# A change to a kernel

A Trainium2 kernel in raw Bass. Each change is traced through the code before it is run; then its result is given, and at the end why.

## The inputs

From the reference program:

~~~python
D_MODEL = 1024
BATCH = 1
SEQ = 128
DEPTH = 2
DEC_BATCH = 1
DEC_SEQ = 2048
PAST_LEN = 256
GRID_W = 64
N_MIXERS = 2
N_ATTN_LAYERS = (DEPTH + 1) // 2
N_MLSTM_LAYERS = DEPTH // 2
HEAD_DIM = 64
N_HEADS = D_MODEL // HEAD_DIM
N_KV_HEADS = N_HEADS // 4
GROUP = N_HEADS // N_KV_HEADS
WINDOW = 128
QBLK = 128
KWIN = QBLK + 2 * WINDOW
ROPE_BASE = 10000.0
ATTN_Q_DIM = N_HEADS * HEAD_DIM
ATTN_KV_DIM = N_KV_HEADS * HEAD_DIM
ATTN_IN_DIM = 2 * ATTN_Q_DIM + 2 * ATTN_KV_DIM
M_HEADS = 8
M_HD = D_MODEL // M_HEADS
M_DIM = M_HEADS * M_HD
M_CHUNK = 64
M_IN_DIM = 5 * M_DIM + 4 * M_HEADS
EPS = 1e-6
kernel_name = 'hybrid_dit_swa_mlstm_step'
_drawn_inputs = setup_inputs
def setup_inputs(seed: int = 0) -> dict:
    key = jax.random.key(seed)
    ks = jax.random.split(key, 24)
    def nrm(k, shape, s):
        return s * jax.random.normal(k, shape, dtype=jnp.float32)
    D = D_MODEL
    i_bias = nrm(ks[19], (N_MLSTM_LAYERS, 2, M_HEADS), 0.1)
    f_bias = 3.0 + nrm(ks[20], (N_MLSTM_LAYERS, 2, M_HEADS), 0.5)
    b_gates = jnp.stack([i_bias[:, 0], f_bias[:, 0], i_bias[:, 1], f_bias[:, 1]], axis=1).reshape(N_MLSTM_LAYERS, 4 * M_HEADS)
    return {
        'x_prompt': nrm(ks[0], (BATCH, SEQ, D), 1.0),
        'x_sample': nrm(ks[1], (DEC_BATCH, DEC_SEQ, D), 1.0),
        'cache_k': nrm(ks[2], (DEC_BATCH, N_ATTN_LAYERS, PAST_LEN, N_KV_HEADS, HEAD_DIM), 1.0),
        'cache_v': nrm(ks[3], (DEC_BATCH, N_ATTN_LAYERS, PAST_LEN, N_KV_HEADS, HEAD_DIM), 1.0),
        'state_C': nrm(ks[4], (DEC_BATCH, N_MLSTM_LAYERS, 2, M_HEADS, M_HD, M_HD), 0.5),
        'state_n': nrm(ks[5], (DEC_BATCH, N_MLSTM_LAYERS, 2, M_HEADS, M_HD), 0.5),
        'state_m': nrm(ks[6], (DEC_BATCH, N_MLSTM_LAYERS, 2, M_HEADS), 0.5),
        'c': nrm(ks[7], (DEC_BATCH, D), 1.0),
        'c_ctx': nrm(ks[8], (D,), 1.0),
        'attn_norm_w': 1.0 + nrm(ks[9], (N_ATTN_LAYERS, D), 0.02),
        'attn_ada_w': nrm(ks[10], (N_ATTN_LAYERS, D, 3 * D), 0.5 * D ** -0.5),
        'attn_ada_b': nrm(ks[11], (N_ATTN_LAYERS, 3 * D), 0.02),
        'attn_w_in': nrm(ks[12], (N_ATTN_LAYERS, D, ATTN_IN_DIM), D ** -0.5),
        'attn_sink': nrm(ks[13], (N_ATTN_LAYERS, N_HEADS), 0.5),
        'attn_w_out': nrm(ks[14], (N_ATTN_LAYERS, ATTN_Q_DIM, D), ATTN_Q_DIM ** -0.5),
        'mlstm_norm_w': 1.0 + nrm(ks[15], (N_MLSTM_LAYERS, D), 0.02),
        'mlstm_ada_w': nrm(ks[16], (N_MLSTM_LAYERS, D, 3 * D), 0.5 * D ** -0.5),
        'mlstm_ada_b': nrm(ks[17], (N_MLSTM_LAYERS, 3 * D), 0.02),
        'mlstm_w_in': nrm(ks[18], (N_MLSTM_LAYERS, D, M_IN_DIM), D ** -0.5),
        'mlstm_b_gates': b_gates,
        'mlstm_w_out': nrm(ks[21], (N_MLSTM_LAYERS, M_DIM, D), M_DIM ** -0.5),
        'final_norm_w': 1.0 + nrm(ks[22], (D,), 0.02),
    }
def setup_inputs(seed=0):
    import zlib
    import numpy as np
    out = dict(_drawn_inputs(seed))
    spreads = {}
    factors = {'state_m': 11.548,
     'attn_norm_w': 2.898,
     'attn_sink': 64.0,
     'final_norm_w': 21.443,
     'cache_k': 8.0,
     'cache_v': 8.0,
     'state_C': 3.294,
     'state_n': 3.922}
    for name, (base, spread) in spreads.items():
        noise = np.random.default_rng([zlib.crc32(name.encode()), seed]).standard_normal(out[name].shape)
        drawn = base * np.exp(spread * noise) if base else spread * noise
        out[name] = __import__('jax').numpy.asarray(drawn.astype(out[name].dtype))
    for name, factor in factors.items():
        out[name] = (out[name] * factor).astype(out[name].dtype)
    return out
~~~

## The kernel

This version passes the check below. Parts that the changes do not touch are left out, as marked.

~~~python
import math
from contextlib import ExitStack
import concourse.bass as bass
from concourse import mybir
F32 = mybir.dt.float32
F32R = mybir.dt.float32r
BF16 = mybir.dt.bfloat16
ALU = mybir.AluOpType
ACT = mybir.ActivationFunctionType
AX = mybir.AxisListType
ds = bass.ds
P = 128
# ... lines 13 to 15 left out
NS = SAMPLE // P
CTX = NS
NT = NS + 1
T = NT * P
PAST = 256
HD = 64
# ... lines 22 to 28 left out
NG = len(GROUPS)
# ... lines 30 to 34 left out
VTILES = KCOLS // P
# ... lines 36 to 52 left out
def at(n):
    return n + 1
class Shelf:
    def __init__(self, nc, base):
        self.nc, self.at = nc, base
# ... lines 58 to 63 left out
def first_stage(E, take, s_first_lo):
    nc = E.nc
    sem = lambda n: E.semaphore(n)
# ... lines 67 to 108 left out
    def sync(sp):
        for n in range(12):
# ... lines 111 to 127 left out
            if n == 7:
                for c0, src in attn_kv_columns(E, 0):
                    sp.dma_start(raw[:, :, c0:c0 + HD], src).then_inc(s_raw, 16)
# ... lines 131 to 136 left out
    def gpsimd(pool):
        def diagonal(n):
# ... lines 139 to 142 left out
            pool.tensor_scalar(diag[n % 2][:, :], E.ident[:, :], rs[:, n:n + 1], None, ALU.mult).then_inc(s_diag, 1)
# ... lines 144 to 158 left out
    def scalar(act):
        with nc.allow_non_contiguous_dma(reason="short vectors"):
            act.dma_start(cnd[:, 0, :], E.a["c"].rearrange("a (p k) -> p (a k)", k=KT)).then_inc(s_cond, 16)
            act.dma_start(cnd[:, 1, :], E.a["c_ctx"].rearrange("(p k) -> p k", k=KT)).then_inc(s_cond, 16)
            act.dma_start(E.ident[:, :], E.a["ident"]).then_inc(s_ident, 16)
# ... lines 164 to 201 left out
    def vector(dve):
# ... lines 203 to 212 left out
        dve.tensor_reduce(sel[:, :], E.ident[:, :].rearrange("p (g r) -> p r g", g=4)[:, 0:2, :], AX.X, ALU.add).then_inc(s_sel, 1)
# ... lines 214 to 224 left out
        def gate_row(n):
# ... lines 226 to 230 left out
            cols = slice((n % 6 - 4) * 512, (n % 6 - 3) * 512)
# ... lines 232 to 296 left out
    def turn_of(pe, n):
# ... lines 298 to 304 left out
        for b in range(4):
            at0 = ((c % 2) * 4 + b) * 2
            ins = pe.matmul(modps[c // 2][:, at0:at0 + 2], rows[n % 2][:, b * P:(b + 1) * P], sel[:, :],
                            start=True, stop=True)
        ins.then_inc(s_turned, 1)
    def tensor(pe):
# ... lines 311 to 334 left out
        pe.transpose(vecps[:, 0:48], vecrows, E.ident[0:48, 0:48]).then_inc(s_vec, 1)
# ... lines 336 to 338 left out
        for t in range(2):
            for h in range(NKV):
                ins = pe.transpose(E.bank[4 + t][:, h * P:(h + 1) * P],
                                   ckr[:, t, h, :, :].rearrange("p r d -> p (r d)"), E.ident[:, :])
# ... lines 343 to 368 left out
class Projection:
    def __init__(self, E, ctx, tag, blocks_per_iter, buffers=None):
        nc = E.nc
        self.E, self.B = E, blocks_per_iter
        sb = lambda n, s, d=F32: ctx.enter_context(nc.sbuf_tensor(f"{tag}_{n}", s, d))
        sem = lambda n: E.semaphore(f"{tag}_{n}")
        self.raw, self.hi, self.lo = buffers or (
            sb("w_raw", [P, KT, P]), sb("w_hi", [P, KT, P], F32R), sb("w_lo", [P, KT, P], F32R))
# ... lines 377 to 387 left out
    def pool_hi(self, pool, n, loads):
        pool.wait_ge(self.s_raw, at(loads * 16))
        for half in range(2):
            if half == 0:
# ... lines 392 to 395 left out
            k = slice(4 * half, 4 * half + 4)
            pool.tensor_copy(self.hi[:, k, :], self.raw[:, k, :]).then_inc(self.s_hi, 1)
    def act_hi(self, act, n, loads):
        act.wait_ge(self.s_raw, at(loads * 16))
        for half in range(2):
            if half == 0:
# ... lines 402 to 404 left out
            k = slice(4 * half, 4 * half + 4)
            act.copy(self.hi[:, k, :], self.raw[:, k, :]).then_inc(self.s_hi, 1)
    def dve_lo(self, dve, n, halves=(0, 1)):
        for half in halves:
            dve.wait_ge(self.s_hi, at(n * 2 + half + 1))
            k = slice(4 * half, 4 * half + 4)
# ... lines 411 to 414 left out
    def pe_slices(self, pe, n, g, bank, k0, k1):
        E = self.E
        t0, t1 = GROUPS[g]
        tok = slice(t0 * P, t1 * P)
# ... lines 419 to 429 left out
def attn_kv_columns(E, kv):
    w_in = E.a["attn_w_in"][0].rearrange("(k p) m -> p k m", p=P)
    return [(0, w_in[:, :, ds(kv * HD + 2 * D, HD)]), (HD, w_in[:, :, ds(kv * HD + (2 * D + NKV * HD), HD)])]
def phase_attn(E):
    nc = E.nc
    SWAP = [(p + 16) % 32 for p in range(32)]
    with ExitStack() as ctx:
        sem = lambda n: E.semaphore(n)
        sb = Shelf(nc, E.attn_where)
        split = lambda name, at0, cols: nc.alloc_sbuf_tensor_at(name, [P, cols], F32R, offset=at0)
        k_lo = split("k_lo", sb.at, KREQ)
        kT = sb("kT", [P, KCOLS])
        gT = sb("gT", [P, T])
        vS = sb("vS", [P, VTILES, HD])
        q_lo = split("q_lo", sb.at, SAMPLE)
        qT = sb("qT", [P, T])
        spare = E.arena
        q_hi = split("q_hi", E.arena_at + 3 * 4 * D, SAMPLE)
        cs = [spare[:, 3 + b, :].rearrange("p (a n) -> p a n", a=2) for b in range(2)]
# ... lines 449 to 456 stand in the diff
        negm, rsum, sarg, esink, den, nsk = (stats[:, x, :, :] for x in range(6))
# ... lines 458 to 464 stand in the diff
        s_khi, s_klo, s_qhi, s_qlo = (sem(x) for x in ("keys_hi", "keys_lo", "queries_hi", "queries_lo"))
        (s_shuf, s_cos, s_rope, s_gth, s_release, s_kdup, s_vT, s_vS, s_kvo, s_kvst, s_ckl, s_cvl,
         s_const, s_sin) = (sem(x) for x in (
            "shuffled", "times_cos", "rotated", "gate_tanh", "proj_bank_free", "k_doubled",
            "v_turned", "v_stored", "kv_out_ready", "kv_out_stored", "cached_k_loaded", "cached_v_loaded",
            "sink_loaded", "times_sin"))
        (s_S, s_nk, s_nm, s_p, s_pT, s_pTA, s_pTB, s_pv, s_sarg, s_es, s_den, s_rd, s_rs, s_gr, s_og, s_ogst) = (
            sem(x) for x in ("scores", "head_sinks", "neg_max", "probs", "probs_turned", "probsT_first_ready",
                             "probsT_second_ready", "pv_done", "sink_minus_max", "sink_exp", "denominator", "recip_den", "recip_spread",
                             "gate_over_den", "o_gated", "o_stored"))
        w_in = E.a["attn_w_in"][0].rearrange("(k p) m -> p k m", p=P)
        s_rq, s_rt, s_rw, s_rb, s_scaled = (sem(x) for x in (
            "recip_turned", "recip_copied", "recip_stored", "recip_rows_loaded", "o_scaled"))
        NU = 2 * NT
        E.og_tile = lambda t, j: t[:, :, (NT - 1 - j) * P:(NT - j) * P]
        early_raw = [E.og_tile(E.h_full, n)[:, 0:KT - 1, :] for n in range(2)]
        early_hi, early_lo = ([E.og_tile(t, n) for n in range(2)] for t in (E.h_hi, E.h_lo))
        s_ogl, s_ohi, s_ewhi, s_eogl, s_ewlo = (sem(x) for x in (
            "early_og_loaded", "early_og_hi", "early_w_hi", "early_og_lo", "early_w_lo"))
        E.w_order = (1, 2, 0, 3, 4, 5, 6, 7)
# ... lines 485 to 488 left out
        NB = 5 * NG
# ... lines 490 to 492 left out
        def width(b):
            return P if b == CTX else 4 * P if b in (0, NS - 1) else 5 * P
        def value_tiles(b):
# ... lines 496 to 501 stand in the diff
            return pair[:, first:first + width(w // 2)]
        def window(b):
            if b == 0:
                return bass.AP(tensor=E.wmask[:, :].tensor, offset=0, ap=[[MASK, P], [3 * P, 2], [1, 2 * P]])
            return E.wmask[:, 0:width(b)]
        def keys_part(i):
            if i == NG:
                return slice(0, PAST)
            t0, wl, wc = lat_ctx(i)
            return slice(KLAT + t0, KLAT + t0 + wl)
        queries_part = lambda i: slice(i * 512, i * 512 + 512)
        QPARTS = SAMPLE // 512
        weighted, spread = E.bank[6][:, 0:P], E.bank[6][:, P:2 * P]
# ... lines 515 to 524 left out
        E.count_from_one = count_from_one
        S = first_stage(E, Shelf(nc, E.attn_where), J.s_lo)
        with nc.Block() as block:
            @block.sync
            def _(sp):
# ... lines 530 to 535 left out
                def rotary(kv, m, g):
                    rope = NG * (0, 1, 0, 2)[m] + g
                    t0, wl, wc = lat_ctx(g)
                    b, rows = rope % 2, HD if m == 0 else P
# ... lines 540 to 543 left out
                def recip_rows(kv, sub):
                    i = kv * 2 + sub
                    sp.wait_ge(s_rope, at(kv * ROPES + NG * (2 + sub)))
                    for r in range(QUADS):
# ... lines 548 to 552 left out
                        for hh in range(2):
                            sp.dma_start(shuf[HD * hh:HD * hh + HD, :], E.recip_dram[i, r, hh:hh + 1, :].partition_broadcast(HD)).then_inc(s_rb, 16)
# ... lines 555 to 562 left out
                for kv in range(NKV):
# ... lines 564 to 570 left out
                    with nc.allow_non_contiguous_dma(reason="rows of one head"):
                        sp.dma_start(kT[:, 0:PAST], E.ckt_dram[:, kv * PAST:(kv + 1) * PAST]).then_inc(s_ckl, 16)
                        sp.wait_ge(s_pv, at(kv * (2 * NT)))
                        sp.dma_start(vS[:, 0:2, :], E.cache_v[:, :, kv * HD:(kv + 1) * HD]).then_inc(s_cvl, 16)
# ... lines 575 to 580 left out
                    with nc.allow_non_contiguous_dma(reason="rows of one head"):
                        sp.dma_start(E.new_k[:, kv * HD:(kv + 1) * HD], kvout[:, 0, :]).then_inc(s_kvst, 16)
                        sp.dma_start(E.new_v[:, kv * HD:(kv + 1) * HD], kvout[:, 1, :]).then_inc(s_kvst, 16)
# ... lines 584 to 591 left out
                    if last:
# ... lines 593 to 603 left out
                        sp.wait_ge(s_pT, at(NKV * (2 * NU)))
# ... lines 605 to 613 left out
                sp.wait_ge(s_kvst, at(32 * NKV))
                sp.wait_ge(s_wo, at(48))
            @block.gpsimd
            def _(pool):
                S.gpsimd(pool)
                pool.sem_inc(J.s_hi, 2)
                def head(kv, last):
                    rope = 0
                    for m, kind in enumerate(kinds):
                        if kind == "g":
                            sub = m // 2 - 1
                            bbase = kv * (2 * NT) + sub * NT
                            def sink_less_max(b):
                                pool.wait_ge(s_nm, at(kv * (2 * NU) + sub * NU + 2 * b + 2))
                                pool.wait_ge(s_es, at(bbase + (b - 1 if b >= 2 else 0)))
# ... lines 629 to 631 left out
                            def scale(r):
# ... lines 633 to 635 left out
                                pool.wait_ge(s_og, at(bbase + 4 * r + 4))
# ... lines 637 to 642 left out
                            for b in range(NT):
# ... lines 644 to 647 left out
                                if b >= LONE:
                                    pool.wait_ge(s_rd, at(bbase + b + 1))
                                    pool.wait_ge(s_pv, at(bbase + b))
                                    settle(E, pool)
                                    pool.tensor_copy(rspr[:, :, :], rden[:, b // 4 % 4, :, b % 4].unsqueeze(2).to_broadcast([P, 2, HD])).then_inc(s_rs, 1)
# ... lines 653 to 662 left out
                        rows, dst, off = (HD, kT, KLAT) if kind == "kv" else (P, qT, 0)
# ... lines 664 to 678 left out
            def _(act):
                S.scalar(act)
                act.wait_ge(s_ready, 1)
                for kv in range(NKV):
                    for g in range(NG):
# ... lines 684 to 687 left out
                        if wc:
                            act.wait_ge(s_release, at(kv * (5 * NG) + NG))
                        ins = act.copy(kT[HD:P, KLAT + t0:KLAT + t0 + wl], kT[0:HD, KLAT + t0:KLAT + t0 + wl])
                        if wc:
                            act.copy(kT[HD:P, KREQ:KREQ + P], kT[0:HD, KREQ:KREQ + P]).then_inc(s_kdup, 1)
# ... lines 693 to 697 left out
                        act.copy(k_hi[:, keys_part(g)], kT[:, keys_part(g)]).then_inc(s_khi, 1)
                    act.wait_ge(s_pv, at(kv * (2 * NT)))
                    for r, (a, z) in enumerate(VGROUPS):
                        act.wait_ge(s_vT, at(kv * 4 + r + 1))
                        n_lat = min(z, NS) - a
                        src = E.bank[4 + r][:, 0:(z - a) * HD].rearrange("p (t d) -> p t d", d=HD)
                        if n_lat:
                            ins = act.copy(vS[:, VT_LAT + a:VT_LAT + a + n_lat, :], src[:, 0:n_lat, :])
                        if z > NS:
                            ins = act.copy(vS[:, VT_REQ:VT_REQ + 1, :], src[:, CTX - a:CTX - a + 1, :])
                        ins.then_inc(s_vS, 1)
                    act.wait_ge(s_kvst, at(kv * 32))
                    act.wait_ge(s_vT, at(kv * 4 + 4))
                    act.copy(kvout[:, 0, :], E.bank[7][:, 0:HD]).then_inc(s_kvo, 1)
                    act.copy(kvout[:, 1, :], E.bank[6][:, 0:HD]).then_inc(s_kvo, 1)
                    act.wait_ge(s_ckl, at(kv * 16 + 16))
                    act.copy(k_hi[:, keys_part(NG)], kT[:, keys_part(NG)]).then_inc(s_khi, 1)
                    for sub in range(2):
                        J.act_hi(act, kv * 5 + 2 + 2 * sub, kv * 6 + 4 + 2 * sub)
                        base = kv * (2 * NU) + sub * NU
                        bbase = kv * (2 * NT) + sub * NT
# ... lines 719 to 736 stand in the diff
                            act.wait_ge(s_den, at(bbase + (b - 1 if b >= 2 else 0)))
                            x = prob[w % 4][:, 0:width(b)]
                            act.activation(x, x, ACT.Exp, bias=negm[:, b % 2, hh:hh + 1], scale=-1.0,
                                           accum_out=rsum[:, b % 2, hh:hh + 1]).then_inc(s_p, 1)
                        act.wait_ge(s_rope, at(kv * ROPES + NG * (2 + sub)))
                        for i in range(QPARTS):
                            act.copy(q_hi[:, queries_part(i)], qT[:, queries_part(i)]).then_inc(s_qhi, 1)
                        act.wait_ge(s_pv, at(bbase))
                        for g in range(NG):
                            w = (GROUPS[g][1] - GROUPS[g][0]) * P
                            u = NG * (2 + 2 * sub) + g
                            act.wait_ge(J.s_unit, at(kv * NB + u + 1))
                            act.wait_ge(s_release, at(kv * NB + u - 1))
                            act.activation(gth[g % 2][:, 0:w], unit_bank(2, g)[:, 0:w], ACT.Tanh, scale=0.5).then_inc(s_gth, 1)
# ... lines 751 to 755 left out
                        for s in range(1, NT + 1):
                            if last and s == CTX:
                                act.wait_ge(s_wo, at(16))
                                act.wait_ge(s_S, at(NKV * (2 * NU) - 2))
# ... lines 760 to 766 stand in the diff
                        if last:
                            act.wait_ge(s_S, at(NKV * (2 * NU)))
                            act.wait_ge(s_nm, at(NKV * (2 * NU)))
                            for k in E.w_order[1:3]:
                                act.copy(E.w_hi[:, k, :], spare[:, k, :]).then_inc(s_ewhi, 1)
            @block.vector
            def _(dve):
# ... lines 774 to 777 left out
                def rope_unit(kv, rope, m, rows, dst, off, req, g):
# ... lines 779 to 781 left out
                    dve.wait_ge(J.s_unit, at(kv * NB + NG * m + g + 1))
# ... lines 783 to 794 left out
                def head(kv, last):
# ... lines 796 to 798 left out
                    for m, kind in enumerate(kinds):
                        sub = m // 2 - 1
                        base = kv * (2 * NU) + sub * NU
                        bbase = kv * (2 * NT) + sub * NT
                        def softmax_max(w):
                            b, hh = w // 2, w % 2
                            n = width(b)
                            dve.wait_ge(s_S, at(base + w + 1))
                            dve.wait_ge(s_pT, at(base + (w - 3 if w >= 4 else 0)))
                            dve.wait_ge(s_p, at(base + (2 * b - 2 if b >= 2 else 0)))
                            dve.wait_ge(s_sarg, at(bbase + (b - 1 if b >= 2 else 0)))
                            settle(E, dve)
                            x, y = prob[w % 4][:, 0:n], scores_of(w)
                            if b == 0:
                                x, y = (t.rearrange("p (a n) -> p a n", a=2) for t in (x, y))
                            dve.tensor_tensor_reduce(x, y, window(b),
# ... lines 815 to 828 stand in the diff
                            dve.wait_ge(s_es, at(bbase + b + 1))
                            dve.tensor_tensor(den[:, p, :], rsum[:, p, :], esink[:, p, :], ALU.add).then_inc(s_den, 1)
                            dve.wait_ge(s_den, at(bbase + b + 1))
                            if b == 0:
# ... lines 833 to 837 left out
                        def gate(b):
                            g = gT[:, b * P:(b + 1) * P]
                            dve.wait_ge(s_pv, at(bbase + b + 1))
# ... lines 841 to 844 left out
                            if b < LONE:
                                dve.scalar_tensor_tensor(g, weighted, 0.5, g, ALU.mult, ALU.mult).then_inc(s_og, 1)
# ... lines 847 to 849 left out
                            dve.tensor_tensor(g, weighted, g, ALU.mult).then_inc(s_og, 1)
# ... lines 851 to 858 left out
                        for g in range(NG):
                            t0, t1 = GROUPS[g]
                            w = (t1 - t0) * P
                            tok = slice(t0 * P, t1 * P)
                            if g == NG - 1 and kind != "g":
                                J.dve_lo(dve, kv * 5 + m + 1)
                            if kind == "kv":
                                if g == 0:
                                    dve.wait_ge(s_S, at(kv * (2 * NU)))
                                rope_unit(kv, rope, m, HD, kT, KLAT, KREQ, g)
                                if g == 0:
                                    dve.wait_ge(s_ogst, at(kv * 32))
                                dve.tensor_copy(gT[HD:P, tok], unit_bank(m, g)[HD:P, 0:w]).then_inc(s_release, 1)
# ... lines 872 to 875 left out
                            elif kind == "q":
# ... lines 877 to 879 left out
                                if lat_ctx(g)[2]:
                                    ins.then_inc(s_release, 1)
                                else:
                                    dve.wait_ge(s_cos, at(kv * ROPES + rope + 1))
                                    dve.sem_inc(s_release, 1)
# ... lines 885 to 887 left out
                            else:
# ... lines 889 to 902 left out
                                dve.scalar_tensor_tensor(gT[:, tok], gth[g % 2][:, 0:w], 1.0, unit_bank(m, g)[:, 0:w],
                                                         ALU.add, ALU.mult).then_inc(s_release, 1)
                        if kind != "g":
                            continue
                        for s in range(1, NT + 2):
                            if 2 <= s < NT:
# ... lines 909 to 915 stand in the diff
                            if s in (6, 8) and not (last and m == 4):
                                J.dve_lo(dve, kv * 5 + m + 1, (s // 2 - 3,))
                            if s in (11, NT - 1) and last and m == 4:
                                n = s // CTX
# ... lines 920 to 922 left out
                            if s >= NT and last and m == 4:
                                k, c = E.w_order[0], slice((s - NT) * 512, (s - NT) * 512 + 512)
# ... lines 925 to 934 left out
            def _(pe):
                def unit(kv, m, g, k0=0, k1=KT):
                    sub = m // 2 - 1
                    if k0 > 0:
                        pass
                    elif kinds[m] == "g":
# ... lines 941 to 947 stand in the diff
                        elif g == 3:
                            pe.wait_ge(s_release, at(kv * NB + NG * m + 1))
                        elif g == 4 and sub == 1:
                            pe.wait_ge(s_og, at(kv * (2 * NT) + NT))
                    elif m != 1 and g < 4:
                        pe.wait_ge(s_nm, at(kv * (2 * NU) + (NU if m == 3 else 0) - (2 if g < 2 and (kv or m) else 0)))
                    else:
                        pe.wait_ge(s_release, at(kv * NB + NG * m + g - 3))
                    J.pe_slices(pe, kv * 5 + m, g, unit_bank(m, g), k0, k1)
                def values_turned(kv):
                    if kv == 0:
                        pe.wait_ge(S.s_ha, NT)
# ... lines 960 to 966 stand in the diff
                        for t in range(a, z):
                            ins = pe.transpose(E.bank[4 + r][:, (t - a) * HD:(t - a + 1) * HD],
                                               gT[HD:P, t * P:(t + 1) * P], E.ident[HD:P, HD:P])
                        ins.then_inc(s_vT, 1)
                def keys_turned(kv):
                    pe.wait_ge(s_kdup, at(kv * NG + NG))
                    pe.transpose(E.bank[7][:, 0:P], kT[:, KREQ:KREQ + P], E.ident[:, :]).then_inc(s_vT, 1)
                def attend(kv, sub, after):
                    m = 2 + 2 * sub
                    base = kv * (2 * NU) + sub * NU
                    bbase = kv * (2 * NT) + sub * NT
                    def scores(b):
                        if b >= 1:
                            pe.wait_ge(s_nm, at(base + 2 * b))
                        rows = [slice(HD * hh, HD * hh + HD) for hh in range(2)]
                        q = [qT[r, b * P:(b + 1) * P] for r in rows]
                        if b == CTX:
                            for hh, r in enumerate(rows):
                                pe.matmul(E.bank[2 * hh + 1][:, 0:P], q[hh], kT[r, KREQ:KREQ + P],
# ... lines 986 to 988 left out
                        t = slice(b * P, (b + 1) * P)
                        parts = ((q_lo, k_hi), (q_hi, k_lo), (q_hi, k_hi))
                        for n, (x, y) in enumerate(parts):
                            for hh, r in enumerate(rows):
                                pe.matmul(E.bank[2 * hh][:, 256:512], x[r, t], y[r, 0:PAST], start=(n == 0), stop=(n == 2))
                        for n, (x, y) in enumerate(parts):
                            for hh, r in enumerate(rows):
                                ins = pe.matmul(E.bank[2 * hh + 1][:, 0:k1 - k0], x[r, t], y[r, k0:k1],
                                                start=(n == 0), stop=(n == 2))
# ... lines 998 to 1012 stand in the diff
                            pe.wait_ge(s_rd, at(bbase + b + 1))
                            pe.transpose(E.bank[6][0:8, P:2 * P], rden[:, b // 4, :, :].rearrange("p h b -> p (h b)"), E.ident[:, :]).then_inc(s_rq, 1)
# ... lines 1015 to 1026 stand in the diff
                        unit(kv, m, g)
                    pe.wait_ge(s_qlo, at((kv * 2 + sub) * QPARTS + QPARTS))
                    pe.wait_ge(s_release, at(kv * NB + NG * m))
                    if sub == 0:
# ... lines 1031 to 1036 left out
                    pe.wait_ge(s_release, at(kv * NB + NG * m + 4))
                    turn(0)
                    for s in range(2, NT + 2):
# ... lines 1040 to 1057 left out
                        if s == 2:
                            pe.wait_ge(s_release, at(kv * NB + NG * m + 5))
# ... lines 1060 to 1062 left out
                def first_tiles(k, og, w, start=False):
                    for n in range(2):
                        for half in range(2):
                            pe.matmul(E.bank[2 * n + half][:, :], og[n][:, k, :], w[:, k, half * 512:half * 512 + 512],
# ... lines 1067 to 1093 left out
                first, second = E.w_order[0:2]
                pe.wait_ge(s_ewhi, at(2))
                first_tiles(second, early_hi, E.w_hi)
                first_tiles(second, early_lo, E.w_hi)
                pe.wait_ge(s_ewlo, at(2))
                first_tiles(first, early_hi, E.w_low)
                pe.wait_ge(s_ewlo, at(3))
                first_tiles(second, early_hi, E.w_low)
def first_output(E, L, take):
    nc = E.nc
    sem = lambda n: E.semaphore(f"{n}_out0")
# ... lines 1105 to 1132 left out
    ybank = [E.PS[:, 0:2, :], E.PS[:, 2:4, :]]
# ... lines 1134 to 1162 left out
    def gpsimd(pool):
# ... lines 1164 to 1170 left out
        def high(n):
# ... lines 1172 to 1175 left out
        for n in range(NT):
# ... lines 1177 to 1182 left out
            if n >= 1:
                high(n - 1)
# ... lines 1185 to 1188 left out
        high(NT - 1)
        pool.wait_ge(s_y, NT)
    def scalar(act):
# ... lines 1192 to 1205 left out
        for k in range(EARLY_W, KT):
            act.copy(w_hi[:, k, :], raw[:, k, :]).then_inc(s_whi, 1)
# ... lines 1208 to 1225 left out
    def vector(dve):
# ... lines 1227 to 1236 left out
        def low(n):
# ... lines 1238 to 1254 left out
        for n in range(NT):
# ... lines 1256 to 1261 left out
            if n >= 2:
                modulate(n - 1)
                low(n - 1)
# ... lines 1265 to 1270 left out
            if n == 1:
                modulate(0)
                low(0)
        modulate(NT - 1)
        low(NT - 1)
        dve.wait_ge(s_y, NT)
    def tensor(pe):
        def product(n, half, k):
# ... lines 1279 to 1350 left out
class GateTiles:
    def __init__(self, E, nat, shelf):
        self.E = E
        tile = lambda name, shape: shelf(f"gt_{name}", shape)
        sem = lambda n: E.semaphore(f"gt_{n}")
# ... lines 1356 to 1376 left out
    def act_abs(self, act, s_chunks):
        pair = lambda t: t[:, :].rearrange("p (d t) -> p d t", d=2)
        forget = lambda t: t[:, :, :].rearrange("p (d x) t -> p d x t", x=2)[:, :, 1, :]
        act.wait_ge(s_chunks, 32)
        act.activation(pair(self.lf), forget(self.G), ACT.Abs).then_inc(self.s_mag, 1)
        act.activation(pair(self.lfc), forget(self.Gc), ACT.Abs).then_inc(self.s_mag, 1)
# ... lines 1383 to 1411 left out
    def dve(self, dve, s_consts, s_m0, J):
        E = self.E
# ... lines 1414 to 1419 left out
        pair = lambda t: t[:, :].rearrange("p (d t) -> p d t", d=2)
# ... lines 1421 to 1432 left out
        for rows, G, lf, b, U, R in sets:
            dve.tensor_tensor(pair(U), part(G, 0), pair(b), ALU.subtract).then_inc(self.s_U, 1)
# ... lines 1435 to 1443 left out
        dve.tensor_tensor(pair(self.EMc), pair(self.bc), pair_of(self.MWc), ALU.add).then_inc(self.s_cem, 1)
# ... lines 1445 to 1471 left out
        dve.tensor_tensor(pair(self.EM), pair(self.b), self.MW[:, 0:2, :], ALU.add).then_inc(self.s_em, 1)
# ... lines 1473 to 1487 left out
    def pe_rows(self, pe):
        E = self.E
        pe.wait_ge(self.s_rev, 1)
        pe.wait_ge(self.s_R, 2)
        for x, t in enumerate((self.R, self.b)):
            for d, order in ((0, E.ident[:, :]), (1, self.rev[:, :])):
                at0 = x * 2 * P + d * P
# ... lines 1495 to 1501 left out
        E = self.E
# ... lines 1503 to 1515 left out
        E = self.E
# ... lines 1517 to 1526 left out
class FinalOutput:
    def __init__(self, E):
        self.E = E
        sem = lambda n: E.semaphore(f"{n}_out1")
# ... lines 1531 to 1534 left out
        slot = lambda h, k: h[:, k, 1024:2048]
# ... lines 1536 to 1545 left out
        self.s_w = [sem(f"w_loaded{half}") for half in range(2)]
# ... lines 1547 to 1557 left out
        with self.E.nc.allow_non_contiguous_dma(reason="512-byte rows"):
            sp.dma_start(self.og_raw[n % 3][:, k0:k1, :], self.E.ogT_dram[k0:k1, :, n * P:(n + 1) * P].rearrange("k p t -> p k t")).then_inc(self.s_og[n % 3], 16)
    def sp_weights(self, sp):
        w_out = self.E.a["mlstm_w_out"][0].rearrange("(k p) m -> p k m", p=P)
        for half in range(2):
            sp.dma_start(self.w_raw[half], w_out[:, :, half * 512:half * 512 + 512]).then_inc(self.s_w[half], 16)
    def sp_early(self, sp):
        E = self.E
# ... lines 1566 to 1594 left out
    def act_first_og(self, act, i, gT):
        hi, raw = self.og_hi[0], self.og_raw[0]
        if i < 2:
            act.wait_ge(self.s_og[0], 16)
            k = slice(0, 4) if i == 0 else slice(4, KT - 1)
            act.copy(hi[:, k, :], raw[:, k, :]).then_inc(self.s_first_hi, 1)
        else:
            act.copy(hi[:, KT - 1, :], gT[:, 0:P]).then_inc(self.s_first_hi, 1)
# ... lines 1603 to 1607 left out
    def act(self, act):
        E = self.E
        for half in range(2):
            act.wait_ge(self.s_w[half], 16)
        for k in range(KT):
            for half in range(2):
                act.copy(self.w_hi[half][:, k, :], self.w_raw[half][:, k, :]).then_inc(self.s_whi, 1)
# ... lines 1615 to 1626 left out
    def dve(self, dve):
        E = self.E
# ... lines 1629 to 1633 left out
        for k in range(KT):
            for half in range(2):
                dve.wait_ge(self.s_whi, 2 * k + half + 1)
# ... lines 1637 to 1660 left out
    def pe(self, pe):
        E = self.E
# ... lines 1663 to 1665 left out
        for i in range(KT + LAG):
            for half in range(2):
                if i < KT:
                    pe.wait_ge(self.s_whi, 2 * i + half + 1)
# ... lines 1670 to 1673 left out
            for half in range(2):
                if k >= 0:
                    pe.wait_ge(self.s_wlo, 2 * k + half + 1)
# ... lines 1677 to 1692 left out
def phase_mlstm(E):
    nc = E.nc
    NB = 5
    E1 = MHD + 1
    with ExitStack() as ctx:
        fixed = Shelf(nc, E.where)
        sb = lambda n, s, d=F32: fixed(f"m_{n}", s, d)
        sem = lambda n: E.semaphore(f"m_{n}")
        E.causal = sb("causal", [P, 2, P])
        E.cols = sb("gate_columns", [P, MH, NT, 3, 2])
        E.decay = sb("decay_factors", [P, 2, MH, NS])
# ... lines 1704 to 1708 left out
        gth = sb("gth", [P, 512])
# ... lines 1710 to 1727 left out
        s_bc = [sem(f"rows_loaded{x}") for x in range(NB)]
# ... lines 1729 to 1735 left out
        NU = 5 * NG
# ... lines 1737 to 1749 left out
        E.count_from_one = count_from_one
# ... lines 1751 to 1754 left out
        EARLY = 12
        with nc.Block() as block:
            @block.sync
            def _(sp):
# ... lines 1759 to 1788 left out
                def head(h, last):
                    sp.wait_ge(s_num, at(h * NT))
                    settle(E, sp)
                    with nc.allow_non_contiguous_dma(reason="normaliser columns"):
                        for d, slot in ((0, 0), (1, NS)):
                            sp.dma_start(CC[:, d, slot, 0:MHD], E.a["state_C"][0, 0, d, ds(h, 1)].rearrange("a d e -> d (a e)")).then_inc(s_st, 16)
                            sp.dma_start(CC[:, d, slot, MHD:E1], E.a["state_n"][0, 0, d, ds(h, 1)].rearrange("a d -> d a")).then_inc(s_st, 16)
# ... lines 1796 to 1803 left out
                    for c in range(NT):
# ... lines 1805 to 1815 left out
                        sp.wait_ge(s_num, at(h * NT + max(c - NB + 1, 0)))
# ... lines 1817 to 1821 left out
                    first = EARLY * P if last else 0
                    if last:
                        sp.wait_ge(s_og, at(h * NT + EARLY))
                        sp.dma_start(E.ogT_dram[h, :, 0:first], gT[:, 0:first]).then_inc(s_oga, 16)
# ... lines 1826 to 1830 left out
                    sp.dma_start(E.ogT_dram[ds(h, 1), :, first:T].rearrange("a p t -> (a p) t"), gT[:, first:T]).then_inc(s_ogst, 16)
# ... lines 1832 to 1838 left out
            def _(pool):
# ... lines 1840 to 1850 left out
                def head(h, last):
                    def rows(c):
                        x = c % NB
                        per = -((x - NT) // NB)
                        pool.wait_ge(s_bc[x], at(h * (16 * per) + 16 * (c // NB + 1)))
# ... lines 1856 to 1876 left out
            def _(act):
                def value_columns(h, g, bank, done):
# ... lines 1879 to 1882 left out
                    act.copy(vt[g % 2][:, 0:w], bank[:, 0:w]).then_inc(s_vev, 1)
                def value_tiles(h, g, bank):
                    t0, t1 = GROUPS[g]
                    act.wait_ge(s_vT, at(h * NG + g + 1))
                    act.copy(v1[:, t0:t1, 0:MHD], bank[:, 0:(t1 - t0) * P].rearrange("p (c e) -> p c e", e=P)).then_inc(s_v1, 1)
# ... lines 1888 to 1904 left out
                def head(h, last):
                    def evac(u):
# ... lines 1907 to 1912 left out
                        elif kinds[m] == "q":
                            act.copy(qT[:, tok], src).then_inc(s_relA, 1)
                        elif kinds[m] == "o":
                            act.activation(gT[:, tok], src, ACT.Tanh, scale=0.5).then_inc(s_relA, 1)
                        else:
                            act.wait_ge(s_relD, at(h * NG + g))
                            act.activation(gth[:, 0:w], src, ACT.Tanh, scale=0.5).then_inc(s_gth, 1)
# ... lines 1920 to 1932 left out
                    for i in range(NA):
# ... lines 1934 to 1941 left out
                        for c in (2 * i - 2, 2 * i - 1):
                            if 0 <= c < NT:
# ... lines 1944 to 1950 left out
                                act.copy(dst, E.bank[6 + c % 2][:, 0:2 * E1].rearrange("p (d e) -> p d e", d=2)).then_inc(s_kvb, 1)
# ... lines 1952 to 1978 left out
            def _(dve):
                O.vector(dve)
                dve.tensor_copy(L.rev[:, :], bass.AP(tensor=E.ident[:, :].tensor, offset=NS - 1, ap=[[P, P], [NS, MH], [-1, NS]])).then_inc(L.s_rev, 1)
# ... lines 1982 to 2061 left out
            def _(pe):
# ... lines 2063 to 2081 left out
                def head(h, last):
# ... lines 2083 to 2094 left out
                    def key_turn(s):
# ... lines 2096 to 2099 left out
                        pe.transpose(E.bank[4 + s % 2][:, 0:P], kT[:, s * P:(s + 1) * P], E.ident[:, :]).then_inc(s_kT, 1)
# ... lines 2101 to 2143 left out
                    for s in range(STEPS):
# ... lines 2145 to 2176 left out
                        if c >= 0:
# ... lines 2178 to 2180 left out
                            pe.transpose(turned, hm[c % 3][:, :], E.ident[:, :]).then_inc(s_hT, 1)
# ... lines 2182 to 2186 left out
def build(nc, a, outs):
    E = Env()
    E.nc, E.a = nc, a
    (E.out_prompt, E.out_sample, new_k, new_v, E.new_C, E.new_n, E.new_m) = outs
    E.out_prompt = E.out_prompt[0]
    E.out_sample = E.out_sample[0]
    E.new_k = new_k[0, 0].rearrange("s h d -> s (h d)")
    E.new_v = new_v[0, 0].rearrange("s h d -> s (h d)")
    E.cache_v = a["cache_v"][0, 0].rearrange("(t p) h d -> p t (h d)", p=P)
    E.x_tile = lambda n: a["x_sample"][0, ds(n * P, P), :] if not isinstance(n, int) else a["x_sample"][0, n * P:(n + 1) * P, :]
    dram = lambda n, s: nc.dram_tensor(n, s, F32, kind="Internal").ap()
    E.gates_dram = dram("gate_rows", [2, 2, D])
    E.ckt_dram = dram("cached_keys_turned", [P, NKV * PAST])
    E.recip_dram = dram("reciprocals_by_token", [2 * NKV, 3, 2, 4 * P])
    E.ogT_dram = dram("gated_output", [KT, P, T])
    E.x1_dram = dram("layer0_output", [T, D])
    E.gate_dram = dram("gates_by_token", [4 * MH, SAMPLE])
    E.gate_ctx_dram = dram("gates_by_token_ctx", [4 * MH, P])
    E.rows_lat = dram("gate_rows_mlstm", [MH * NS, 4, P])
    E.rows_ctx = dram("gate_rows_mlstm_ctx", [MH, 4, P])
    with ExitStack() as ctx:
        sb = lambda n, s, d=F32: ctx.enter_context(nc.sbuf_tensor(n, s, d))
        E.s_tick = ctx.enter_context(nc.semaphore("tick"))
        E.s_kept = ctx.enter_context(nc.semaphore("last_attention_output_stored"))
# ... lines 2211 to 2214 left out
        E.semaphore = semaphore
        E.from_one = lambda: list(phase_semaphores)
# ... lines 2217 to 2220 left out
        E.start_at_one = start_at_one
# ... lines 2222 to 2227 left out
        E.PS = ctx.enter_context(nc.psum_tensor("psum", [P, 8, 512], F32))
        E.bank = [E.PS[:, b, :] for b in range(8)]
        E.ident = sb("ident", [P, P])
        E.eps = sb("eps", [P, 1])
        E.one = sb("one", [P, 1])
        E.hscale = sb("hscale", [P, 2, 2, KT])
        E.hshift = sb("hshift", [P, 2, 2, KT])
# ... lines 2235 to 2273 left out
    row, col = (t // 64).astype(f), (t % 64).astype(f)
# ... lines 2275 to 2291 left out
~~~

## The check

Each version is built for the chip and then run in the instruction-level simulator with its race detector on. The run must end, and the outputs must be finite and agree with the reference within bounds. A version can fail by a data race, a semaphore race, a deadlock, NaN or inf, wrong values, a read of memory that it has not written, or a refusal by the build. The simulator fills memory that was never written with NaN and refuses most reads of bytes that still belong to an earlier tile.

## Change 1, to the kernel above

~~~diff
--- before.py
+++ after.py
@@ -449,8 +449,8 @@
         shuf = spare[:, 5, 0:512]
         flat = spare[:, :, :].rearrange("p a n -> p (a n)")
         prob = [flat[:, 5 * D + 512 + b * 640:5 * D + 512 + (b + 1) * 640] for b in range(4)]
-        probT = [sb(f"probT{b}", [P, 2, 5, P]) for b in range(2)]
-        gth = [probT[1][:, :, :, :].rearrange("p h t q -> p (h t q)")[:, e * 512:(e + 1) * 512] for e in range(2)]
+        probT = [sb(f"probT{b}", [P, 10, P]) for b in range(2)]
+        gth = [probT[1][:, :, :].rearrange("p t q -> p (t q)")[:, e * 512:(e + 1) * 512] for e in range(2)]
         k_hi = sb("k_hi", [P, KREQ], F32R)
         sink = sb("sink", [P, NHEAD])
         stats = sb("stats", [P, 6, 2, 2])
@@ -458,7 +458,7 @@
         rden = sb("rden", [P, 4, 2, 4])
         rspr = sb("rspr", [P, 2, HD])
         rturned = sb("rturned", [8, P])
-        kvout = probT[0][:, 0, 0, :].rearrange("p (a d) -> p a d", a=2)
+        kvout = probT[0][:, 0, :].rearrange("p (a d) -> p a d", a=2)
         J = Projection(E, ctx, "attn", 5, E.first_w)
         s_cs = [sem(f"rotary_loaded{b}") for b in range(2)]
         s_wo = sem("w_out_loaded")
@@ -496,6 +496,15 @@
             if b == CTX:
                 return [VT_REQ]
             return [0, 1] + [VT_LAT + b + x for x in (-1, 0, 1) if 0 <= b + x < NS]
+        PAIRED = 8
+        LONG = NS - 2
+        def long_before(b):
+            return min(max(b - 1, 0), LONG)
+        def turned_half(slot, half):
+            if slot < PAIRED:
+                return E.bank[4 + half][:, slot * HD:(slot + 1) * HD]
+            at0 = (slot - PAIRED) * P + half * HD
+            return E.bank[7][:, at0:at0 + HD]
         def scores_of(w):
             pair = E.PS[:, 2 * (w % 2):2 * (w % 2) + 2, :].rearrange("p a n -> p (a n)")
             first = 256 if w // 2 < CTX else 512
@@ -719,18 +728,16 @@
                         def sink_exp(b):
                             act.wait_ge(s_sarg, at(bbase + b + 1))
                             act.activation(esink[:, b % 2, :], sarg[:, b % 2, :], ACT.Exp).then_inc(s_es, 1)
-                        def turned_second(b):
+                        def turned_pairs(b):
                             act.wait_ge(s_pT, at(base + 2 * b + 2))
                             if b == 0 and sub == 0:
                                 act.wait_ge(s_kvst, at(kv * 32 + 32))
+                            if b == 1:
+                                act.wait_ge(s_release, at(kv * NB + NG * (3 + 2 * sub)))
                             act.wait_ge(s_pv, at(bbase + (b - 1 if b >= 2 else 0)))
-                            n = min(4, len(value_tiles(b)))
-                            ins = act.copy(probT[b % 2][:, 1, 0:n, :],
-                                           E.bank[5][:, 0:n * P].rearrange("p (t q) -> p t q", t=n))
-                            if len(value_tiles(b)) == 5:
-                                ins = act.copy(probT[b % 2][:, :, 4, :],
-                                               E.bank[7][:, 0:2 * P].rearrange("p (h q) -> p h q", h=2))
-                            ins.then_inc(s_pTB, 1)
+                            n = min(PAIRED, 2 * len(value_tiles(b)))
+                            act.copy(probT[b % 2][:, 0:n, :].rearrange("p t (a q) -> p t a q", a=2),
+                                     E.PS[:, 4:6, 0:n * HD].rearrange("p a (t q) -> p t a q", q=HD)).then_inc(s_pTB, 1)
                         def exponential(b, hh):
                             w = 2 * b + hh
                             act.wait_ge(s_nm, at(base + w + 1))
@@ -760,7 +767,7 @@
                                 act.copy(E.w_hi[:, 1, :], spare[:, 1, :]).then_inc(s_ewhi, 1)
                             if 2 <= s < NT:
                                 exponential(s, 0)
-                            turned_second(s - 1)
+                            turned_pairs(s - 1)
                             if 2 <= s < NT:
                                 exponential(s, 1)
                                 sink_exp(s)
@@ -815,14 +822,13 @@
                                                      scale=-(HD ** -0.5), scalar=nsk[:, sub, hh:hh + 1],
                                                      op0=ALU.add, op1=ALU.min,
                                                      accum_out=negm[:, b % 2, hh:hh + 1]).then_inc(s_nm, 1)
-                        def turned_first(b):
-                            dve.wait_ge(s_pT, at(base + 2 * b + 1))
+                        def turned_rest(b):
+                            if len(value_tiles(b)) < 5:
+                                return
+                            dve.wait_ge(s_pT, at(base + 2 * b + 2))
                             dve.wait_ge(s_pv, at(bbase + (b - 1 if b >= 2 else 0)))
-                            if b == 0 and sub == 0:
-                                dve.wait_ge(s_kvst, at(kv * 32 + 32))
-                            n = min(4, len(value_tiles(b)))
-                            dve.tensor_copy(probT[b % 2][:, 0, 0:n, :],
-                                            E.bank[4][:, 0:n * P].rearrange("p (t q) -> p t q", t=n)).then_inc(s_pTA, 1)
+                            dve.tensor_copy(probT[b % 2][:, PAIRED:10, :],
+                                            E.bank[7][:, 0:2 * P].rearrange("p (t q) -> p t q", t=2)).then_inc(s_pTA, 1)
                         def denominators(b):
                             p = b % 2
                             dve.wait_ge(s_p, at(base + 2 * b + 2))
@@ -909,7 +915,7 @@
                                 softmax_max(2 * s)
                                 softmax_max(2 * s + 1)
                             if s < NT + 1:
-                                turned_first(s - 1)
+                                turned_rest(s - 1)
                                 denominators(s - 1)
                             if s >= 2:
                                 gate(s - 2)
@@ -941,7 +947,7 @@
                         if g == 0 and sub == 0:
                             pe.wait_ge(s_vS, at(kv * 3 + 3))
                         elif g == 0:
-                            pe.wait_ge(s_pTA, at(kv * (2 * NT) + NT))
+                            pe.wait_ge(s_pTA, at(kv * (2 * LONG) + LONG))
                             pe.wait_ge(s_pTB, at(kv * (2 * NT) + NT))
                         elif g == 2 and sub == 0:
                             pe.wait_ge(s_kvo, at(kv * 2 + 2))
@@ -960,7 +966,7 @@
                         pe.wait_ge(S.s_hd, NT)
                     pe.wait_ge(s_release, at(kv * NB + NG))
                     pe.wait_ge(s_og, at(kv * (2 * NT)))
-                    pe.wait_ge(s_pTA, at(kv * (2 * NT)))
+                    pe.wait_ge(s_pTA, at(kv * (2 * LONG)))
                     pe.wait_ge(s_pTB, at(kv * (2 * NT)))
                     settle(E, pe)
                     for r, (a, z) in enumerate(VGROUPS):
@@ -998,15 +1004,23 @@
                                 if n == 2:
                                     ins.then_inc(s_S, 1)
                     def turn(b):
-                        pe.wait_ge(s_pTA, at(bbase + b))
+                        pe.wait_ge(s_pTA, at((kv * 2 + sub) * LONG + long_before(b)))
                         pe.wait_ge(s_pTB, at(bbase + b))
-                        for hh in range(2):
-                            w = 2 * b + hh
-                            pe.wait_ge(s_p, at(base + w + 1))
-                            for t in range(len(value_tiles(b))):
-                                out = E.bank[4 + hh][:, t * P:(t + 1) * P] if t < 4 else E.bank[7][:, hh * P:(hh + 1) * P]
-                                ins = pe.transpose(out, prob[w % 4][:, t * P:(t + 1) * P], E.ident[:, :])
-                            ins.then_inc(s_pT, 1)
+                        n = len(value_tiles(b))
+                        first = [(0, t) for t in range(n)]
+                        second = [(1, t) for t in range(n)]
+                        low = first + second
+                        high = first[0:4] + second[3:5] + first[4:5] + second[0:3] if n == 5 else low
+                        waited = 0
+                        for pair in zip(low, high):
+                            for half, (hh, t) in enumerate(pair):
+                                if hh >= waited:
+                                    pe.wait_ge(s_p, at(base + 2 * b + hh + 1))
+                                    waited = hh + 1
+                                r = slice(half * HD, half * HD + HD)
+                                ins = pe.transpose(turned_half(hh * n + t, half), prob[(2 * b + hh) % 4][r, t * P:(t + 1) * P],
+                                                   E.ident[r, r])
+                        ins.then_inc(s_pT, 2)
                     def pv(b):
                         pe.wait_ge(s_og, at(bbase + b))
                         if b < LONE and b % 4 == 3:
@@ -1015,12 +1029,12 @@
                         if b >= LONE:
                             pe.wait_ge(s_rs, at((kv * 2 + sub) * (NT - LONE) + b - LONE + 1))
                             pe.transpose(spread, rspr[:, :, :].rearrange("p h d -> p (h d)"), E.ident[:, :])
-                        pe.wait_ge(s_pTA, at(bbase + b + 1))
+                        pe.wait_ge(s_pTA, at((kv * 2 + sub) * LONG + long_before(b + 1)))
                         pe.wait_ge(s_pTB, at(bbase + b + 1))
                         tiles = value_tiles(b)
                         for t, v in enumerate(tiles):
                             for hh in range(2):
-                                ins = pe.matmul(weighted[HD * hh:HD * hh + HD, :], vS[:, v, :], probT[b % 2][:, hh, t, :],
+                                ins = pe.matmul(weighted[HD * hh:HD * hh + HD, :], vS[:, v, :], probT[b % 2][:, hh * len(tiles) + t, :],
                                                 start=(t == 0), stop=(t == len(tiles) - 1))
                         ins.then_inc(s_pv, 1)
                     for g in range(3):
~~~

### Trace

1. Hunks, in diff order.
 - `probT[b]` goes from [P,2,5,P] to [P,10,P] (same 5120 bytes per partition); `gth` and `kvout` are re-viewed.
 - New `PAIRED`=8, `LONG`=14, `long_before`, `turned_half` (banks 4, 5, 7).
 - ACT `turned_second` becomes `turned_pairs`: banks 4 and 5 to slots 0..7, `s_pTB`, a new `s_release` wait at b==1.
 - ACT call site renamed.
 - DVE `turned_first` becomes `turned_rest`: bank 7 to slots 8..9, `s_pTA` only for long blocks, `s_kvst` wait gone.
 - DVE call site renamed.
 - PE `unit` and `values_turned`: new `s_pTA` counts.
 - PE `turn`: 64-row half transposes, one `s_pT` increment of 2.
 - PE `pv`: new count and new slot index.

2. Views. Old `probT[0][:,0,0,:]` and new `probT[0][:,0,:]` are both columns 0..127, so `kvout` is unmoved. `gth` is columns 0..1023 of `probT[1]` before and after. No space is added.

3. Block lengths. `value_tiles`: b=0 gives 2+2=4, b=1..14 give 5, b=15 gives 4, b=16 gives 1. There are 14 long blocks, equal to NS-2. `long_before`: b=0→0, 1→0, 2→1, 8→7, 15→14, 16→14, 17→14. That is the number of long blocks below b at every point.

4. `s_pTA` counts. `turned_rest` increments 14 times per sub, 28 per kv. `turn(b)` waits (kv*2+sub)*14+`long_before(b)`: turn(1) needs 0 new, turn(2) needs block 1's, turn(15) needs all 14. `pv(b)` uses b+1: pv(0) 0, pv(1) 1, pv(14) 14, pv(16) 14. `unit` for sub 1 waits kv*28+14, and `values_turned` waits kv*28. All are reachable and exact. Unprinted lines may mention `s_pTA`; nothing is claimed of them.

5. Slots at n=5. `low` is slots 0..9. `high` is first[0:4] = 0..3, second[3:5] = 8,9, first[4:5] = 4, second[0:3] = 5,6,7. All ten halves are written once each. At n=4 both lists are 0..7, at n=1 both are 0,1.
 Columns: slot 7 in bank 4 is 448..511, inside the 2 KiB bank. Slot 9 half 1 in bank 7 is 192..255, inside the `0:2 * P` that DVE reads.

6. Operand legality of the transposes. Input is `prob[...][r, t*P:(t+1)*P]`, [64,128]; identity is `E.ident[r, r]`, [64,64] starting at the same partition 0 or 64; output is [128,64]. The same kind of operand is used by `gT[HD:P, ...]` with `E.ident[HD:P, HD:P]`. Output is fp32, so the narrow-transpose rule is not involved.

7. Can two row tiles meet in one bank? The Trainium skill's PSUM page says that TensorE writes from different row tiles must not access one bank at the same time. Pair by pair (low/high): 0..3 are banks 4/5; 4,5 are 4/7; 6,7 are 4/5; 8,9 are 7/5. No pair shares a bank.
 Bank 7 changes row tile between high of pair 5 and low of pair 8. Between them come low 6, high 6, low 7, high 7. Low 8 must follow low 6 and low 7 on its own rows, while high 5 began beside low 5; the tensor engine page has matmuls start and end in program order. Two full transposes on the low rows separate the writes, so simultaneous access does not arise on this ordering. No semaphore stands between them, so this stays the spot to weigh.

8. `s_p` waits in `turn`. At n=5: pair 0 low has hh=0≥0, waits base+2b+1, `waited`=1. Pair 4 high is (1,3), 1≥1, waits base+2b+2, `waited`=2, before its read of the second head. Pair 5 low (1,0) comes after it. At n=4 the second wait is at pair 4 low, at n=1 at pair 1 low. Every read is covered.

9. `s_pT` increment of 2 on the last transpose. It totals 34 per sub, as `NU` = 2*NT expects, and `at(NKV * (2 * NU))` on SP still matches. `softmax_max(4)` waits base+1, now met only when turn(0) is whole; w=6 waits base+3, met by turn(1). These are later, never earlier. The last transpose is high pair 9, and matmuls complete in order, so it covers all. Is 2 allowed on a compute increment? The Trainium skill's summary speaks of compute semaphores by 1 against 16 for DMA; it names no refusal of 2. The printed `pool.sem_inc(J.s_hi, 2)` is another instruction form, so it settles nothing, and some risk stays.

10. Evacuation shapes. n=8: source `E.PS[:, 4:6, 0:512]` as p t a q is [128,8,2,64]; destination [128,8,128] with a=2 is [128,8,2,64]. Slot t, half a, query q lands at column a*64+q, the query order. n=2 for b=16 gives slots 0,1. Reading several banks in one ScalarE instruction is stated to work on trn2. `turned_rest` copies bank 7's 256 columns to slots 8,9 as [128,2,128]; each slot is half 0 then half 1. `pv` reads `hh * len(tiles) + t`, the slot used by `turn`.

11. Overwrites of `probT`. `turned_pairs(1)` covers columns 0..1023 of `probT[1]`, all of `gth`. Could DVE still be reading `gth`? The new wait is NG*(3+2*sub), the release count after all NG gate units of m=2+2*sub, and each gate read carries `.then_inc(s_release, 1)`. That orders it. DVE makes all these increments before its s loop, so there is no cycle. `turned_rest` touches columns 1024..1279 only, outside `gth` and `kvout`, so dropping the DVE `s_kvst` wait leaves nothing bare; ACT keeps that wait at b==0, sub==0.
 Both evacuators wait `s_pv` for b-1 blocks, hence pv(b-2), the last reader of the same parity. ACT rewriting `gth` waits `s_pv` at bbase, and `kvout` waits kv*(2*NT).

12. Bank reuse. turn(b) waits `s_pTB` at bbase+b, so banks 4 and 5 of b-1 are read out, and `s_pTA` guards bank 7 whenever b-1 is long. The first gate unit of sub 1 waits all of `s_pTB` and all 14 of `s_pTA`, which covers 4, 5 and 7. `values_turned` waits both as well. turn(0) follows the release count +4 and uses banks 4 and 5 only, as its old form did; turn(1), the first to use bank 7, comes after turn(0) and so follows that count too.

13. Deadlock trial, s=2. DVE softmax_max(4) waits turn(0), which needs p0, p1. ACT exponential(2,0) waits DVE, then `turned_pairs(1)` waits turn(1), which needs p2, p3 from earlier and `s_pTB` +1 from ACT's s=1. DVE `turned_rest(1)` needs turn(1); gate(0) needs pv(0), which needs `s_pTB` +1. At s=16 DVE's `turned_rest(15)` returns at once, and turn(16) asks only 14. At s=17 gate(15) waits pv(15), which needs `s_pTB` 16, from ACT's s=16. No circle appears.

14. Removed DVE waits at b=0, 15, 16 (`s_pT`, `s_pv`). `denominators` has its own `s_p` and `s_es` waits, `gate` its own `s_pv`, and later `softmax_max` its own `s_pT`. Nothing printed leaned on the lost ones; the late `E.w_low` writes are left out.

15. Weighing. No certain fault is found. The riskiest new accesses are ACT's write over `gth`, closed by the added `s_release` wait, and bank 7 written from both row tiles, closed by the order of `high` and in-order matmuls. The increment of 2 and hidden `s_pTA` users are lesser doubts. The forecast is a pass.

Verdict before the run: it passes the check (chance of passing: 81 in 100).

### Result

The version failed with a data race.

~~~text
PsumBankConflict: PSUM bank conflict (core 0): PE WRITE(psum) and the earlier PE WRITE(psum) both use PSUM bank 7, partitions 0-31, and nothing orders them: the earlier instruction is PE instruction #719 and engine PE is only synchronized with PE instructions through #695. PSUM collision: two Tensor Engine matmuls from different row tiles (stationary operands at SBUF partitions 64 and 0, tiling mode 64x128) write the same PSUM bank quadrant (partitions 0-127 and 0-127) without ordering. The PE array runs different row tiles of one tiling mode concurrently; on trn2 this is NRT error 1004 (PSUM_COLLISION) at 4 or more fp32 columns per matmul and silently wrong sums at 1-2 columns.
Prior Instruction I-8971 :  PE Matmult out=[dt.float32@psum_set+3776:[[4096, 128], [1, 64]]] in=[dt.float32@ident_set+8256:[[128, 64], [1, 64]], dt.float32@arena_51_set+532352:[[8192, 64], [1, 128]]] start_tensor_calc=True stop_tensor_calc=True is_transpose=True tile_size=(64, 128) tile_position=(64, 0) 
Current Instruction I-8976 :  PE Matmult out=[dt.float32@psum_set+3584:[[4096, 128], [1, 64]]] in=[dt.float32@ident_set:[[128, 64], [1, 64]], dt.float32@arena_51_set+7936:[[8192, 64], [1, 128]]] start_tensor_calc=True stop_tensor_calc=True is_transpose=True tile_size=(64, 128) tile_position=(0, 0) 
~~~

## Trying a fix

Both writes are `turn`'s in one long block. The prior, offset 3776 from partition 64, is high pair 5: slot 9, second half. The current, offset 3584 from partition 0, is low pair 8: slot 8, first half. Both lie in bank 7; PE is synchronized only through #695, the prior being #719. Step 7 named this spot but took program order and two transposes between for separation; row tiles run concurrently, so neither separates the writes. The set-off is `turned_half`'s last line, sending both halves of slots 8 and 9 to bank 7. A repair here can be one row tile per bank or a completion wait. Splitting `s_pT` for such a wait would alter what `softmax_max` counts. Full 128-row transposes for these slots need neither. Banks 4 and 5 each receive one row tile here.

~~~diff
--- before.py
+++ after.py
@@ -502,8 +502,5 @@
             return min(max(b - 1, 0), LONG)
         def turned_half(slot, half):
-            if slot < PAIRED:
-                return E.bank[4 + half][:, slot * HD:(slot + 1) * HD]
-            at0 = (slot - PAIRED) * P + half * HD
-            return E.bank[7][:, at0:at0 + HD]
+            return E.bank[4 + half][:, slot * HD:(slot + 1) * HD]
         def scores_of(w):
             pair = E.PS[:, 2 * (w % 2):2 * (w % 2) + 2, :].rearrange("p a n -> p (a n)")
@@ -1008,17 +1005,17 @@
                         pe.wait_ge(s_pTB, at(bbase + b))
                         n = len(value_tiles(b))
-                        first = [(0, t) for t in range(n)]
-                        second = [(1, t) for t in range(n)]
-                        low = first + second
-                        high = first[0:4] + second[3:5] + first[4:5] + second[0:3] if n == 5 else low
-                        waited = 0
-                        for pair in zip(low, high):
-                            for half, (hh, t) in enumerate(pair):
-                                if hh >= waited:
-                                    pe.wait_ge(s_p, at(base + 2 * b + hh + 1))
-                                    waited = hh + 1
-                                r = slice(half * HD, half * HD + HD)
-                                ins = pe.transpose(turned_half(hh * n + t, half), prob[(2 * b + hh) % 4][r, t * P:(t + 1) * P],
-                                                   E.ident[r, r])
+                        for hh in range(2):
+                            pe.wait_ge(s_p, at(base + 2 * b + hh + 1))
+                            for t in range(n):
+                                slot = hh * n + t
+                                x = prob[(2 * b + hh) % 4][:, t * P:(t + 1) * P]
+                                if slot >= PAIRED:
+                                    at0 = (slot - PAIRED) * P
+                                    ins = pe.transpose(E.bank[7][:, at0:at0 + P], x, E.ident[:, :])
+                                    continue
+                                for half in range(2):
+                                    r = slice(half * HD, half * HD + HD)
+                                    ins = pe.transpose(turned_half(slot, half), prob[(2 * b + hh) % 4][r, t * P:(t + 1) * P],
+                                                       E.ident[r, r])
                         ins.then_inc(s_pT, 2)
                     def pv(b):
~~~

In `turn`, bank 4 now takes only partitions 0 to 63, bank 5 only 64 to 127, and bank 7 only full transposes, so no two row tiles share a bank there. Slots 8 and 9 keep their 256 columns, and `s_pT` still rises by 2 on the last transpose. In a long block two full transposes now follow the half ones. Left-out users of `s_pTA`, or late writes that leaned on the removed DVE waits, could still fail; a pass is likelier. Chance of passing: 80 in 100.

The patched version passed the check.

The pass confirms that the patched version has no ordering fault that the check finds; it was not run on a chip. The patch cures the fault and adds no wait. It gives up the half-row form for slots 8 and 9 of long blocks; the other eight keep it. "need neither" is false: full transposes supply one row tile for bank 7 in `turn`. No run tested a hunk alone.

## Why change 1 failed

The rule that row tiles may not access one bank at the same time, with software synchronising them, stands on the Trainium skill's PSUM page and in the message. Program order on the TensorE queue is no such synchronisation. Before the change each transpose in `turn` used all 128 rows, so no second row tile wrote bank 7 there.

By the message, overlapping writes of this kind are error 1004 on trn2 at 4 or more fp32 columns, and silently wrong sums at 1-2. Whether these two overlap across four transposes was not tested on a chip.

The trace in hindsight. Step 7 found the place and closed it wrongly: "Two full transposes on the low rows separate the writes, so simultaneous access does not arise on this ordering." It took matmuls that start and end in program order as separated in time. The tensor engine page that gives this order also shows matmuls of different row tiles running together, about 4 ns apart at start. Step 7 itself recorded "No semaphore stands between them", which was the finding. Step 15 repeated the error by calling bank 7 "closed by the order of `high` and in-order matmuls".

The slots in step 5 and the bank list in step 7 are right. Step 9's doubt about the increment of 2 named no fault, and the patched version keeps `ins.then_inc(s_pT, 2)`.

To carry over. When a change splits matmuls or transposes into row tiles, list each bank and 32-partition quadrant written from more than one row tile of one tiling mode, and either give it a single row tile or require an explicit drain between the writes or a semaphore wait, direct or through another engine, that follows the earlier tile's completion; other instructions in between and in-order completion on the TensorE queue do not count by themselves.
